# A change to a kernel

A Trainium2 kernel in raw Bass. Each change is traced through the code before it is run; then its result is given, and at the end why.

## The inputs

From the reference program:

~~~python
D_MODEL = 1024
BATCH = 1
SEQ = 256
DEPTH = 1
EPS = 1e-6
NEG_INF = -1e30
FORCE_BONUS = 1e4
NSA_HEADS = 8
NSA_KV_GROUPS = 2
NSA_HPG = NSA_HEADS // NSA_KV_GROUPS
NSA_HEAD_DIM = 64
CMP_BLOCK = 32
CMP_STRIDE = 16
CMP_HIDDEN = 128
SEL_BLOCK = 64
SEL_TOPK = 16
N_LOCAL_FORCED = 2
WINDOW = 512
SEL_Q_CHUNK = 64
Q_BLOCK = 128
MLA_HEADS = 8
MLA_Q_LORA = 256
MLA_KV_LORA = 128
MLA_NOPE_DIM = 64
MLA_ROPE_DIM = 32
MLA_V_DIM = 64
ROPE_THETA = 10000.0
PEER_HEADS = 8
PEER_N_KEYS = 128
PEER_N_EXPERTS = PEER_N_KEYS * PEER_N_KEYS
PEER_QUERY_DIM = 256
PEER_TOPK = 16
PEER_TOKEN_CHUNK = 256
NSA_Q_W = NSA_HEADS * NSA_HEAD_DIM
NSA_KV_W = NSA_KV_GROUPS * NSA_HEAD_DIM
NSA_GATE_W = 3 * NSA_HEADS
MLA_OUT_W = MLA_HEADS * MLA_V_DIM
IN_SPLITS = (NSA_Q_W, NSA_KV_W, NSA_KV_W, NSA_KV_W, NSA_KV_W, NSA_KV_W, NSA_KV_W, NSA_GATE_W,
             MLA_Q_LORA, MLA_KV_LORA, MLA_ROPE_DIM, D_MODEL, D_MODEL)
IN_WIDTH = sum(IN_SPLITS)
~~~

The reference program's inputs, by name, type and shape:

~~~text
x: float32 [1, 256, 1024]
positions: int32 [1, 256]
norm1_g: float32 [1, 1024]
w_in: float32 [1, 1024, 3768]
nsa_cmp_pos_k: float32 [1, 32, 64]
nsa_cmp_w1_k: float32 [1, 2048, 128]
nsa_cmp_w2_k: float32 [1, 128, 64]
nsa_cmp_pos_v: float32 [1, 32, 64]
nsa_cmp_w1_v: float32 [1, 2048, 128]
nsa_cmp_w2_v: float32 [1, 128, 64]
mla_q_norm_g: float32 [1, 256]
mla_kv_norm_g: float32 [1, 128]
mla_w_uq: float32 [1, 256, 768]
mla_w_ukv: float32 [1, 128, 1024]
w_branch_nsa: float32 [1, 512, 1024]
w_branch_mla: float32 [1, 512, 1024]
w_out: float32 [1, 1024, 1024]
norm2_g: float32 [1, 1024]
peer_w_query: float32 [1, 1024, 2048]
peer_sub_keys_1: float32 [1, 128, 128]
peer_sub_keys_2: float32 [1, 128, 128]
peer_expert_down: float32 [1, 16384, 1024]
peer_expert_up: float32 [1, 16384, 1024]
norm_f_g: float32 [1024]
~~~

## The kernel

This version passes the check below. Parts that the changes do not touch are left out, as marked.

~~~python
from contextlib import ExitStack
import numpy as np
import concourse.bass as bass
from concourse import mybir
F32 = mybir.dt.float32
U32 = mybir.dt.uint32
I32 = mybir.dt.int32
ALU = mybir.AluOpType
ACT = mybir.ActivationFunctionType
AXX = mybir.AxisListType.X
P = 128
DM = 1024
TOK = 256
NT = TOK // P
KC = DM // P
HD = 64
NH = 8
# ... lines 18 to 20 left out
NK = 128
TOP = 16
EPS = 1e-6
NEG = -1e30
LOWEST = -3e38
GELU_C = 0.044715
GELU_S = float(np.sqrt(2.0 / np.pi))
RING = 8
SLOTS = TOP
# ... lines 30 to 40 stand in the diff
CHUNKS = [(C_CQ, MLA_W), (C_KCMP, 512), (C_KWIN, 280), (0, 512)] + [(C_GN + 512 * c, 512) for c in range(4)]
CHUNK_UNITS = (2, 7, 10, 14)
class Steps:
    def __init__(self, eng, sem):
        self.eng, self.sem, self.n, self.turn = eng, sem, 0, 0
    def link(self, ins):
        ins.then_inc(self.sem, 1)
        self.n += 1
        self.eng.wait_ge(self.sem, self.turn + self.n)
    def mark(self, ins):
        ins.then_inc(self.sem, 1)
        self.n += 1
    def wait(self):
# ... lines 54 to 68 stand in the diff
        def sb(name, words, dt=F32):
            return ctx.enter_context(nc.sbuf_tensor(name, [P, words], dt))
        def sem(name):
            return ctx.enter_context(nc.semaphore(name))
        region_q = sb("region_q", 16384)
        region_w = sb("region_w", 16384)
# ... lines 75 to 85 left out
        stat = sb("stat", 64)
        io16 = sb("io16", 16)
        o_mla1 = sb("o_mla1", 512)
        banks = [ctx.enter_context(nc.psum_tensor(f"bank{i}", [P, 512], F32)) for i in range(4)]
# ... lines 90 to 92 left out
        def view(t, at, *dims):
            n = int(np.prod(dims))
            v = t[:, at:at + n]
            if len(dims) == 2:
                return v.rearrange("p (a b) -> p a b", a=dims[0])
            if len(dims) == 3:
                return v.rearrange("p (a b c) -> p a b c", a=dims[0], b=dims[1])
            return v
        xs = view(x_sb, 0, 2, 1024)
        gt = view(gates, 0, 2, 2048)
        xTv = view(xT, 0, 8, 256)
        gfb = view(xT, 0, 1024)
        oTv = view(oT, 0, 8, 256)
# ... lines 106 to 110 left out
        at = [8192]
# ... lines 112 to 126 left out
        wq = view(region_q, 0, KC, 2048)
# ... lines 128 to 130 left out
        at[0] = 4096
# ... lines 132 to 146 left out
        at[0] = 2 * NH * QKW + NH * 2 * HD
# ... lines 148 to 151 left out
        pos_row = in_w(2, 16)
        assert at[0] <= 4096
        fold = sb("fold", 32)[:, :]
# ... lines 155 to 162 stand in the diff
            at[0] += int(np.prod(dims))
            return v
        qT = in_b(4, 256)
        keyT = [in_b(256) for _ in range(2)]
# ... lines 167 to 181 left out
        at[0] = 0
        q_tok = in_b(256)
        q_T = in_b(256)
        top_v = in_b(2, TOP)
        top_if = in_b(2, TOP)
        scrap = in_b(256)
        cand = in_b(256)
        scrap2 = in_b(256)
        hot = in_b(512)
        ts_v = in_b(TOP)
# ... lines 192 to 198 stand in the diff
        assert at[0] <= 5376
        top_i = sb("top_i", 32, U32)
        pos_i = sb("pos_i", 16, U32)
        ab_i = sb("ab_i", 32, U32)
        chosen = sb("chosen", STEPS * TOP, U32)
# ... lines 204 to 207 left out
        win0_in = [sem(f"win0_in{k}") for k in range(KC)]
# ... lines 209 to 242 left out
        y_mm, y_used, merged = sem("y_mm"), sem("y_used"), sem("merged")
        wo_half = sem("wo_half")
        mg_mm, mg_cp, wo_mm, h_ready = sem("mg_mm"), sem("mg_cp"), sem("wo_mm"), sem("h_ready")
        ssq2, xt2_mm, xt2_cp, back_mm = sem("ssq2"), sem("xt2_mm"), sem("xt2_cp"), sem("back_mm")
        q_mm, q_cp, qt_mm, qt_cp, key_mm = (sem(n) for n in ("q_mm", "q_cp", "qt_mm", "qt_cp", "key_mm"))
        qd_cp, added = sem("qd_cp"), sem("added")
        keys_read, top_ready, exp_ready, soft_ready = (sem(n) for n in ("keys_read", "top_ready", "exp_ready", "soft_ready"))
        chosen_ready, best_ready = sem("chosen_ready"), sem("best_ready")
        dn_in = [sem(f"dn_in{r}") for r in range(RING)]
        up_in = [sem(f"up_in{r}") for r in range(RING)]
        dn_used, up_used = sem("dn_used"), sem("up_used")
        poly_ready, tanh_ready, cof_ready, diag_ready = (sem(n) for n in ("poly_ready", "tanh_ready", "cof_ready", "diag_ready"))
        xn_in = sem("xn_in")
        hy_ready, ssq3, out_ready, out_sem = sem("hy_ready"), sem("ssq3"), sem("out_ready"), sem("out_sem")
        half_used, hg_ready, out_act = sem("half_used"), sem("hg_ready"), sem("out_act")
        own_dve, own_act, own_pool = sem("own_dve"), sem("own_act"), sem("own_pool")
        UNITS = [(kind, t, j) for kind in ("sel", "win", "mla") for t in range(2) for j in range(4)]
# ... lines 260 to 275 left out
            return banks[6 + q % 2][:, 0:256]
        def view_trig_in(v):
            return v[:, 3:5, :].rearrange("p c (t f) -> p c t f", t=2)
# ... lines 279 to 291 stand in the diff
            return table[:, bass.ds(s * TOP + ranks.start, ranks.stop - ranks.start)]
        def of_slot(table, s, k):
            return table[:, bass.ds(s * TOP + k, 1)]
# ... lines 295 to 297 left out
        tok_rows = [slice(t * P, (t + 1) * P) for t in range(2)]
# ... lines 299 to 301 left out
        def out1(half):
            return gt[:, 1, DM + half * 512:DM + (half + 1) * 512]
        first_qT = [banks[6][:, 0:P], banks[7][:, 256:256 + P]]
        RSTD, GELU_C2, GELU_S1, HALF = 18, 36, 38, 40
        def per_token(what, t):
# ... lines 307 to 317 stand in the diff
            def load_chunk(c):
                c0, n = CHUNKS[c]
                if c == 0:
                    for k in range(KC):
# ... lines 322 to 392 left out
        def _(pool):
# ... lines 394 to 482 left out
            def rstd_h(t):
# ... lines 484 to 488 left out
                pool.tensor_scalar(out=per_token(GELU_C2, t), in0=of_h, scalar1=of_h, scalar2=GELU_C, op0=ALU.mult, op1=ALU.mult).then_inc(rstd2, 1)
                pool.tensor_scalar(out=per_token(GELU_S1, t), in0=of_h, scalar1=GELU_S, scalar2=None, op0=ALU.mult).then_inc(rstd2, 1)
                pool.tensor_scalar(out=per_token(HALF, t), in0=of_h, scalar1=0.5, scalar2=None, op0=ALU.mult).then_inc(rstd2, 1)
            rstd_h(0)
            def gather(row, arrived, table, k, s):
                pool.indirect_dma_start(
                    out=row, out_offset=None, in_=table,
                    in_offset=bass.IndirectOffsetOnAxis(ap=of_slot(chosen, s, k), axis=0)).then_inc(arrived, 16)
            def down(n):
                s, k = n // SLOTS, n % SLOTS
                if n == 0:
                    pool.wait_ge(best_ready, 1)
                elif n == 1:
                    pool.wait_ge(chosen_ready, 1)
                elif 0 < s < 2 and k % 8 == 0 or n == 8:
# ... lines 504 to 550 stand in the diff
        @block.scalar
        def _(act):
            own = Steps(act, own_act)
            def copy(out_, in_, scale=1.0):
                return act.activation(out_, in_, ACT.Copy, scale=scale)
            for t in range(2):
                act.wait_ge(x_in[t], 16)
                act.activation(gt[:, t, DM + 512:2 * DM], xs[:, t, 512:DM], ACT.Square, scale=float(DM ** -0.5),
                               accum_out=stat[:, 12 + t:13 + t]).then_inc(ssq[t], 1)
            for t in range(2):
                act.wait_ge(rstd1, t + 1)
                copy(gt[:, t, 512:DM], xs[:, t, 512:DM], stat[:, 2 + t:3 + t]).then_inc(xn_act, 1)
# ... lines 563 to 578 left out
            for t in range(2):
                act.activation(rope[:, t, 0:8, :], mla_tok[:, t, 0:256].rearrange("p (a b) -> p a b", a=8), ACT.Square,
                               accum_out=stat[:, 4 + 2 * t:5 + 2 * t]).then_inc(ssq_mla, 1)
                act.activation(rope[:, t, 8:12, :], mla_tok[:, t, 256:384].rearrange("p (a b) -> p a b", a=4), ACT.Square,
                               accum_out=stat[:, 5 + 2 * t:6 + 2 * t]).then_inc(ssq_mla, 1)
# ... lines 584 to 663 left out
            def mergedT_copy(t):
                for half in range(2):
                    act.wait_ge(mg_mm, 2 * t + half + 1)
                    copy(xTv[:, 4 * half:4 * half + 4, tok_rows[t]],
                         banks[mg_bank(t, half)][:, :].rearrange("p (a b) -> p a b", a=4), 0.5).then_inc(mg_cp, 1)
            def square_h(t):
                for half in range(2):
                    act.wait_ge(h_ready, 2 * t + half + 1)
                    at_sum = 32 + 2 * t + half
                    act.activation(mla_gate(t, half), xs[:, t, cols[half]], ACT.Square, accum_out=stat[:, at_sum:at_sum + 1]).then_inc(ssq2, 1)
            def scaledT_copy(t):
                act.wait_ge(g2_in, 16)
                for half in range(2):
# ... lines 677 to 680 left out
                    last.then_inc(xt2_cp, 1)
            def back_copy():
                for half in range(2):
                    act.wait_ge(back_mm, half + 1)
                    own.mark(copy(xn1[:, cols[half]], banks[xt2_bank(1, half)][:, :]))
            def fill_xn1():
                own.wait()
                act.wait_ge(dn_used, NH * SLOTS)
                for half in range(2):
                    copy(xn_ps[:, cols[half]], xn1[:, cols[half]]).then_inc(xn_in, 1)
            def first_query_copy():
                act.wait_ge(q_mm, 1)
                copy(q_T[:, 0:P], first_qT[0]).then_inc(qt_cp, 1)
            def query_copy(p):
                act.wait_ge(q_mm, p + 2)
                copy(q_tok, banks[6][:, 0:256]).then_inc(q_cp, 1)
            def queryT_copy(p):
                act.wait_ge(qt_mm, p)
                copy(q_T, banks[6][:, 256:512]).then_inc(qt_cp, 1)
            def softmax_exp(p):
# ... lines 701 to 751 stand in the diff
            act.wait_ge(hg_ready, 1)
            act.wait_ge(rstd3, 2)
            copy(out1(1), out1(1), stat[:, 27:28]).then_inc(out_act, 1)
        @block.vector
        def _(dve):
# ... lines 757 to 762 left out
            def normedT_copy(t, half):
                dve.wait_ge(xt_mm, 2 * t + half + 1)
                dve.tensor_tensor(out=xTv[:, 4 * half:4 * half + 4, tok_rows[t]],
                                  in0=banks[xt_bank(t, half)][:, :].rearrange("p (a b) -> p a b", a=4),
                                  in1=bc(g1c[:, 4 * half:4 * half + 1], [[1, 4], [0, P]]), op=ALU.mult).then_inc(xt_cp, 1)
# ... lines 768 to 964 left out
            def gated(t, n):
                dve.wait_ge(y_mm, 4 * t + n + 1)
                part = gt[:, t, n * 512:(n + 1) * 512]
                dve.scalar_tensor_tensor(out=part, in0=part, scalar=1.0, in1=banks[y_bank(t, n)][:, :], op0=ALU.add,
                                         op1=ALU.mult).then_inc(y_used, 1)
# ... lines 970 to 973 left out
            def residual(t, half):
                dve.wait_ge(wo_mm, 2 * t + half + 1)
                dve.wait_ge(x_back[t], 16)
                part = xs[:, t, cols[half]]
                dve.tensor_tensor(out=part, in0=part, in1=banks[wo_bank(t, half)][:, :], op=ALU.add).then_inc(h_ready, 1)
# ... lines 979 to 1015 left out
            def decode(p, ranks, shift):
# ... lines 1017 to 1022 left out
                own.wait()
                own.mark(dve.tensor_copy(ab3[1], ab3[0]))
                yield
                own.wait()
# ... lines 1027 to 1030 left out
                own.wait()
                own.mark(dve.tensor_tensor(out=hot4, in0=hot4, in1=bc(top_if[:, 0, 0:1], [[TOP, 2], [0, 8], [1, n]]), op=ALU.mult))
                yield
                own.wait()
                own.mark(dve.tensor_reduce(out=r12[:, :, ranks], in_=hot4, axis=AXX, op=ALU.add))
                yield
                own.wait()
                if p == 0:
                    ranks = slice(max(ranks.start, 1), ranks.stop)
# ... lines 1040 to 1076 stand in the diff
                own.wait()
                for half in range(2):
                    own.mark(dve.max(top_v[:, half, rest], left[half]))
                yield
                own.wait()
# ... lines 1082 to 1086 left out
                own.wait()
                dve.tensor_copy(top_if[:, :, rest], top_i3[:, :, rest]).then_inc(keys_read, 1)
                own.mark(dve.match_replace(scrap2, ts_v[:, best], cand, LOWEST))
                yield
                own.wait()
                own.mark(dve.max(ts_v[:, rest], scrap2))
                yield
                own.wait()
# ... lines 1095 to 1100 left out
            def choose(p, t):
# ... lines 1102 to 1116 left out
                own.wait()
                yield
                own.mark(dve.tensor_copy(ab_f.rearrange("p a b -> p (a b)"), ab_i[:, :]))
                own.wait()
# ... lines 1121 to 1124 left out
                own.wait()
# ... lines 1126 to 1128 left out
                own.wait()
                yield
                own.mark(dve.tensor_reduce(out=r12.rearrange("p h a -> p (h a)"), in_=hot.rearrange("p (q b) -> p q b", b=TOP), axis=AXX, op=ALU.add))
                own.wait()
                yield
# ... lines 1134 to 1160 stand in the diff
            def add_row(k, at=slice(0, DM)):
                arrived, count = up_landed(LAST * SLOTS + k)
                dve.wait_ge(arrived, count)
                return dve.scalar_tensor_tensor(out=xs[:, 1, at], in0=up_row(LAST * SLOTS + k, at), scalar=of_slot(cof, LAST, k),
                                                in1=xs[:, 1, at], op0=ALU.mult, op1=ALU.add)
            def norm_f(t, at=slice(0, DM)):
                dve.scalar_tensor_tensor(out=xs[:, t, at], in0=xs[:, t, at], scalar=stat[:, 26 + t:27 + t], in1=gfb[:, at],
# ... lines 1168 to 1222 stand in the diff
            def turns(first, last, t):
                behind = own.n
                with dve.Fori(first, last) as i:
                    own.turn = (i - first) * OWN_TURN
# ... lines 1227 to 1233 stand in the diff
            turn(NH, 1, 1, 1)
            dve.wait_ge(up_used, NH * SLOTS)
            own.mark(add_y(0, 0))
            own.mark(add_y(0, 1))
            own.wait()
            dve.engine_nop().then_inc(hy_ready, 1)
            turns(NH + 1, LAST - 1, 1)
            dve.wait_ge(gf_in, 16)
# ... lines 1242 to 1255 stand in the diff
            dve.wait_ge(added, 1)
            dve.wait_ge(up_used, LAST * SLOTS + len(WEIGHED))
            link(add_y(1, 1))
            for k in HALVED:
                link(add_row(k, cols[1]))
            dve.tensor_tensor_reduce(out=gt[:, 1, cols[1]], in0=xs[:, 1, cols[1]], in1=xs[:, 1, cols[1]], scale=1.0 / DM, scalar=EPS,
                                     op0=ALU.mult, op1=ALU.add, accum_out=stat[:, 29:30]).then_inc(ssq3, 1)
            dve.tensor_tensor(out=out1(1), in0=xs[:, 1, cols[1]], in1=gfb[:, cols[1]], op=ALU.mult).then_inc(hg_ready, 1)
            dve.wait_ge(ssq3, 3)
# ... lines 1265 to 1269 left out
        def _(pe):
            idn = ident[:, :]
            def mm(out_, lhsT, rhs, start=True, stop=True):
                return pe.matmul(out_, lhsT, rhs, start=start, stop=stop)
# ... lines 1274 to 1446 left out
            def turn(n):
                t = UNITS[n][1]
                pe.wait_ge(p_ready, 2 * n + 2)
                if n >= 2:
                    pe.wait_ge(pt_cp, n - 1)
                elif n == 1:
                    pe.wait_ge(ptc_cp, 2)
                for e in range(2):
                    for c in range(t + 1):
                        at_ = (e * (t + 1) + c) * P
                        last = tr(banks[2 + n % 2][:, at_:at_ + P], P_sb[n % 2][:, e, c * P:(c + 1) * P])
                last.then_inc(pt_mm, 1)
# ... lines 1459 to 1504 left out
            def branch_part(t, n, ks):
# ... lines 1506 to 1509 left out
                if 3 in ks:
                    last.then_inc(y_mm, 1)
# ... lines 1512 to 1514 left out
            def mergedT(t, half):
                if t == 0:
                    pe.wait_ge(merged, half + 1)
                else:
                    pe.wait_ge(y_used, 7 + half)
                for k in range(4):
                    to, at_ = banks[mg_bank(t, half)][:, k * P:(k + 1) * P], (4 * half + k) * P
                    if t == 0:
                        last = tr(to, gt[:, 0, at_:at_ + P])
                    else:
                        mm(to, gt[:, 1, at_:at_ + P], idn, True, False)
# ... lines 1526 to 1537 stand in the diff
                for k in range(4):
                    last = tr(banks[xt2_bank(t, half)][:, k * P:(k + 1) * P], xs[:, t, (4 * half + k) * P:(4 * half + k + 1) * P])
                last.then_inc(xt2_mm, 1)
            def back(t, signal):
                pe.wait_ge(xt2_cp, 2 * t + 2)
                for half in range(2):
                    for k in range(4):
                        last = tr(banks[xt2_bank(t, half)][:, k * P:(k + 1) * P], oTv[:, 4 * half + k, tok_rows[t]])
                    last.then_inc(signal, 1)
            def first_query(d, half):
                pe.wait_ge(xt2_cp, half + 1)
                for k in range(4 * half, 4 * half + 4):
# ... lines 1550 to 1564 stand in the diff
                for half in range(2):
                    last = tr(banks[6][:, 256 + half * P:256 + (half + 1) * P], q_tok[:, half * P:(half + 1) * P])
                last.then_inc(qt_mm, 1)
            def key_scores(p):
                pe.wait_ge(qt_cp, p + 1)
                if not isinstance(p, int) or p > 0:
                    pe.wait_ge(keys_read, p)
                for half in range(2):
                    last = mm(banks[7][:, half * P:(half + 1) * P], q_T[:, half * P:(half + 1) * P], skT[:, half * P:(half + 1) * P])
                last.then_inc(key_mm, 1)
            def weigh(k, s, start=False, stop=(), nth=None):
                pe.wait_ge(diag_ready, s * SLOTS + (k if nth is None else nth) + 1)
                n = s * SLOTS + k
                arrived, count = up_landed(n)
                pe.wait_ge(arrived, count)
                for half in range(2):
                    last = mm(banks[expert_bank(s, half)][:, :], diag[:, k, :], up_row(n, cols[half]), start, half in stop)
                last.then_inc(up_used, 1)
            def weigh_half(k, nth, stop):
                pe.wait_ge(diag_ready, LAST * SLOTS + nth + 1)
                n = LAST * SLOTS + k
                arrived, count = up_landed(n)
# ... lines 1587 to 1614 left out
            first_query(0, 1)
            first_query(1, 1)
            pe.wait_ge(qd_cp, 1)
# ... lines 1618 to 1689 stand in the diff
                weigh(k, LAST, stop=(1,) if k == WEIGHED[-1] else (), nth=nth)
            for nth, k in enumerate(HALVED):
                last = weigh_half(k, len(WEIGHED) + nth, stop=k == HALVED[-1])
# ... lines 1693 to 1717 left out
~~~

## The check

Each version is built for the chip and then run in the instruction-level simulator with its race detector on. The run must end, and the outputs must be finite and agree with the reference within bounds. A version can fail by a data race, a semaphore race, a deadlock, NaN or inf, wrong values, a read of memory that it has not written, or a refusal by the build. The simulator fills memory that was never written with NaN and refuses most reads of bytes that still belong to an earlier tile.

## Change 1, to the kernel above

~~~diff
--- before.py
+++ after.py
@@ -30,11 +30,13 @@
 STEPS = 2 * NH
 LAST = STEPS - 1
 DIAGS = SLOTS
-LAG = 5
-ADDED = (1, 3, 5, 7, 9, 11)
+FOUR = 4
+LEAD = 6
+EARLY = 2 * SLOTS
+ADDED = (11,)
 HALVED = (13, 14, 15)
 WEIGHED = [k for k in range(SLOTS) if k not in ADDED + HALVED]
-TAIL = STEPS * SLOTS - SLOTS - LAG
+WEIGHED_OR_HALVED = [k for k in range(SLOTS) if k not in ADDED]
 C_KCMP, C_VCMP, C_KSEL, C_VSEL, C_KWIN, C_VWIN, C_GATE, C_CQ, C_GN = (
     512, 640, 768, 896, 1024, 1152, 1280, 1304, 1720)
 MLA_W = 416
@@ -54,15 +56,17 @@
         self.eng.wait_ge(self.sem, self.turn + self.n)
 def bc(ap, dims):
     return bass.AP(ap.tensor, ap.offset, [list(ap.ap[0])] + [list(d) for d in dims])
-def up_place(n):
-    if n < TAIL:
-        return False, n % RING, n // RING + 1
-    i = n - TAIL
-    turn, i = i // (2 * RING), i % (2 * RING)
-    if i % 2:
-        return True, i // 2, STEPS * SLOTS // RING + 1 + turn
-    slot = (TAIL + i // 2) % RING
-    return False, slot, (TAIL + i // 2) // RING + 1 + turn
+def dn_place(n):
+    if n < EARLY:
+        return n % FOUR, n // FOUR + 1
+    slot, turn = n % RING, (n - EARLY) // RING + 1
+    return slot, turn + (EARLY // FOUR if slot < FOUR else 0)
+def dn_before(n):
+    if n < EARLY:
+        return n - FOUR if n >= FOUR else None
+    if n < EARLY + RING:
+        return EARLY - FOUR + n % RING if n % RING < FOUR else None
+    return n - RING
 def block_program(nc, a, out):
     ctx = ExitStack()
     with ctx:
@@ -155,8 +159,8 @@
         w2kd, w2v, hvrep = sb("w2kd", P)[:, :], sb("w2v", HD)[:, :], sb("hvrep", P)[:, :]
         cmpw = view(sb("cmpw", 320), 0, 5, 64)
         ring_dn = [gates[:, 0:1024], gates[:, 1024:2048], dn_spare[:, :], view(pool_bd, 5376, 1024)]
-        ring_dn += [view(region_w, 1024 * r, 1024) for r in range(4)]
-        ring_up = view(region_w, 4096, RING, 1024)
+        ring_dn += [view(region_w, 8192 + 1024 * r, 1024) for r in range(4)]
+        ring_up = view(region_w, 0, RING, 1024)
         at[0] = 0
         def in_b(*dims):
             v = view(pool_bd, at[0], *dims)
@@ -192,7 +196,7 @@
         ab_f = in_b(2, TOP)
         r12 = in_b(2, TOP)
         soft, cof = (in_b(STEPS * TOP) for _ in range(2))
-        hdn, dots = in_b(TOP), in_b(TOP)
+        hdn = in_b(TOP)
         gel = in_b(3, TOP)
         diag = in_b(DIAGS, P)
         d_stat = in_b(16)
@@ -279,13 +283,13 @@
         def xt_bank(t, half):
             return ((2, 3), (0, 1))[t][half]
         def mg_bank(t, half):
-            return ((4, 5), (0, 1))[t][half]
+            return ((4, 5), (2, 3))[t][half]
         def xt2_bank(t, half):
             return ((4, 5), (2, 3))[t][half]
         def wo_bank(t, half):
             return 2 + half
         def y_bank(t, n):
-            return ((4, 6, 7, 5), (0, 1, 2, 3))[t][n]
+            return ((4, 6, 7, 5), (2, 3, 2, 3))[t][n]
         def tile_of(s):
             return s // NH
         def of_step(table, s, ranks=slice(0, TOP)):
@@ -307,11 +311,11 @@
             return stat[:, what + t:what + t + 1]
         cols = [slice(half * 512, (half + 1) * 512) for half in range(2)]
         def up_row(n, at=slice(0, DM)):
-            low, slot, _ = up_place(n)
-            return ring_dn[slot][:, at] if low else ring_up[:, slot, at]
+            return ring_up[:, n % RING, at]
         def up_landed(n):
-            low, slot, count = up_place(n)
-            return (dn_in if low else up_in)[slot], 16 * count
+            return up_in[n % RING], 16 * (n // RING + 1)
+        def four(q):
+            return slice(FOUR * q, FOUR * q + FOUR)
         block = ctx.enter_context(nc.Block())
         @block.sync
         def _(sp):
@@ -504,47 +508,31 @@
                     pool.wait_ge(chosen_ready, n // 8 + 1)
                 elif k == 0:
                     pool.wait_ge(chosen_ready, s + 3)
-                if n >= RING:
-                    pool.wait_ge(dn_used, n - RING + 1)
-                gather(ring_dn[k % RING], dn_in[k % RING], a["expert_down"], k, s)
+                slot, before = dn_place(n)[0], dn_before(n)
+                if before is not None:
+                    pool.wait_ge(dn_used, before + 1)
+                else:
+                    if slot >= FOUR:
+                        pool.wait_ge(wo_half, 1)
+                gather(ring_dn[slot], dn_in[slot], a["expert_down"], k, s)
             def up(n):
                 s, k = n // SLOTS, n % SLOTS
-                low, slot, turn = up_place(n)
-                if n >= TAIL + 2 * RING:
-                    pool.wait_ge(up_used, n - 2 * RING + 1)
-                elif low:
-                    pool.wait_ge(dn_used, (STEPS - 1) * SLOTS + RING + slot + 1)
-                elif n >= TAIL:
-                    pool.wait_ge(up_used, TAIL - RING + (n - TAIL) // 2 + 1)
-                elif n >= RING:
+                if n >= RING:
                     pool.wait_ge(up_used, n - RING + 1)
+                elif n in (0, FOUR):
+                    pool.wait_ge(y_mm, 6 + 2 * (n // FOUR))
                 gather(up_row(n), up_landed(n)[0], a["expert_up"], k, s)
-            for n in range(13):
-                if n == RING // 2:
-                    pool.wait_ge(y_mm, 6)
+            for n in range(LEAD + 1):
                 down(n)
-            pool.wait_ge(y_mm, 8)
-            for n in range(4):
-                up(n)
-                down(13 + n)
-            for n in range(17, 20):
-                down(n)
-            pool.wait_ge(wo_half, 1)
-            for n in range(4, RING):
-                up(n)
-                down(16 + n)
-            done = 16 + RING
-            for n in range(RING, STEPS * SLOTS):
-                if n == SLOTS:
+            for n in range(STEPS * SLOTS):
+                if n == 4 * SLOTS:
                     rstd_h(1)
                 if n == 10 * SLOTS:
                     pool.wait_ge(ssq3, 1)
                     rstd(stat[:, 26:27], stat[:, 24:25], DM).then_inc(rstd3, 1)
                 up(n)
-                for _ in range(2):
-                    if done <= n + SLOTS + LAG and done < STEPS * SLOTS:
-                        down(done)
-                        done += 1
+                if n + LEAD + 1 < STEPS * SLOTS:
+                    down(n + LEAD + 1)
             pool.wait_ge(ssq3, 3)
             own.link(pool.tensor_tensor(out=stat[:, 27:28], in0=stat[:, 28:29], in1=stat[:, 29:30], op=ALU.add))
             pool.tensor_tensor(out=stat[:, 27:28], in0=stat[:, 27:28], in1=stat[:, 63:64], op=ALU.pow).then_inc(rstd3, 1)
@@ -701,51 +689,56 @@
                 act.wait_ge(top_ready, p + 1)
                 act.activation(of_step(soft, p), ts_v, ACT.Exp, bias=d_stat[:, 0:1], scale=per_token(RSTD, tile_of(p)),
                                accum_out=d_stat[:, 1:2]).then_inc(exp_ready, 1)
-            def gelu_tanh(s):
-                act.wait_ge(poly_ready, s + 1)
-                act.activation(gel[:, 1, :], gel[:, 0, :], ACT.Tanh, scale=per_token(GELU_S1, tile_of(s))).then_inc(tanh_ready, 1)
+            def gelu_tanh(s, q):
+                act.wait_ge(poly_ready, FOUR * s + q + 1)
+                act.activation(gel[:, 1, four(q)], gel[:, 0, four(q)], ACT.Tanh, scale=per_token(GELU_S1, tile_of(s))).then_inc(tanh_ready, 1)
             def diagonal(k, s):
-                if k == 0:
-                    act.wait_ge(cof_ready, s + 1)
+                act.wait_ge(cof_ready, FOUR * s + k // FOUR + 1)
                 if s > 0:
                     act.wait_ge(up_used, (s - 1) * SLOTS + k + 1)
                 act.activation(diag[:, k, :], ident[:, :], ACT.Copy, scale=of_slot(cof, s, k)).then_inc(diag_ready, 1)
             mergedT_copy(0)
             square_h(0)
             first_query_copy()
-            softmax_exp(0)
             query_copy(1)
             queryT_copy(1)
-            mergedT_copy(1)
-            softmax_exp(1)
-            query_copy(2)
-            queryT_copy(2)
-            gelu_tanh(0)
+            softmax_exp(0)
             for s in range(LAST):
-                for k in range(SLOTS):
-                    if s == NH - 4 and k == SLOTS - 1:
+                for q in range(FOUR):
+                    gelu_tanh(s, q)
+                    if s == NH - 1 and q == FOUR - 1:
+                        fill_xn1()
+                    for k in range(FOUR * q, FOUR * q + FOUR):
+                        diagonal(k, s)
+                    if s == 0 and q == 0:
+                        query_copy(2)
+                    if s == 0 and q == 1:
+                        queryT_copy(2)
+                    if s == 0 and q == 2:
+                        mergedT_copy(1)
+                        softmax_exp(1)
+                    if s == 1 and q == 0:
+                        softmax_exp(2)
+                    if s == NH // 2 and q == 0:
                         scaledT_copy(1)
+                    if s == NH // 2 and q == 1:
                         back_copy()
-                    diagonal(k, s)
-                if s == 0:
-                    query_copy(3)
-                    queryT_copy(3)
-                    square_h(1)
-                if s == NH + 1:
-                    act.wait_ge(hy_ready, 1)
-                    act.activation(gt[:, 1, 0:DM], xs[:, 0, :], ACT.Square, accum_out=stat[:, 24:25]).then_inc(ssq3, 1)
-                if s + 2 < STEPS:
-                    softmax_exp(s + 2)
-                if s + 4 < STEPS:
-                    query_copy(s + 4)
-                    queryT_copy(s + 4)
-                gelu_tanh(s + 1)
-                if s + 1 == NH - 1:
-                    fill_xn1()
-            for k in WEIGHED:
-                diagonal(k, LAST)
-            for nth, k in enumerate(HALVED):
-                diagonal(k, LAST)
+                    if s == 2 and q == 2:
+                        square_h(1)
+                    if s == NH + 1 and q == 0:
+                        act.wait_ge(hy_ready, 1)
+                        act.activation(gt[:, 1, 0:DM], xs[:, 0, :], ACT.Square, accum_out=stat[:, 24:25]).then_inc(ssq3, 1)
+                    if q == 1 and s + 3 < STEPS:
+                        query_copy(s + 3)
+                    if q == 2 and s + 3 < STEPS:
+                        queryT_copy(s + 3)
+                    if q == 3 and 1 <= s < STEPS - 2:
+                        softmax_exp(s + 2)
+            for q in range(FOUR):
+                gelu_tanh(LAST, q)
+                for k in range(FOUR * q, FOUR * q + FOUR):
+                    if k not in ADDED:
+                        diagonal(k, LAST)
             act.wait_ge(half_used, 1)
             act.activation(gt[:, 1, cols[0]], banks[expert_bank(LAST, 0)][:, :], ACT.Square, scale=float(DM ** -0.5),
                            accum_out=stat[:, 28:29]).then_inc(ssq3, 1)
@@ -1040,37 +1033,42 @@
                 dve.scalar_tensor_tensor(out=of_step(chosen, p, ranks), in0=r12[:, 0, ranks], scalar=float(NK), in1=r12[:, 1, ranks],
                                          op0=ALU.mult, op1=ALU.add).then_inc(chosen_ready, 1)
                 yield
-            def choose_by_eight(p):
+            def choose_best(p):
+                best = slice(0, 8)
+                keys = [banks[7][:, half * NK:(half + 1) * NK] for half in range(2)]
+                index = [top_i[:, half * TOP:(half + 1) * TOP] for half in range(2)]
+                top_i3 = top_i[:, :].rearrange("p (a b) -> p a b", a=2)
+                dve.wait_ge(key_mm, p + 1)
+                for half in range(2):
+                    own.mark(dve.max(top_v[:, half, best], keys[half]))
+                yield
+                own.wait()
+                few = cand[:, 0:64]
+                own.mark(dve.tensor_tensor(out=few.rearrange("p (a b) -> p a b", a=8), in0=bc(top_v[:, 0, 0:1], [[1, 8], [0, 8]]),
+                                           in1=bc(top_v[:, 1, 0:1], [[0, 8], [1, 8]]), op=ALU.add))
+                for half in range(2):
+                    own.mark(dve.max_index(index[half][:, best], top_v[:, half, best], keys[half]))
+                yield
+                own.wait()
+                if p > 0:
+                    dve.wait_ge(exp_ready, p)
+                own.mark(dve.tensor_copy(top_if[:, :, best], top_i3[:, :, best]))
+                own.mark(dve.max(ts_v[:, best], few))
+                yield
+                own.wait()
+                own.mark(dve.max_index(pos_i[:, best], ts_v[:, best], few))
+                if p == 0:
+                    dve.scalar_tensor_tensor(out=chosen[:, 0:1], in0=top_if[:, 0, 0:1], scalar=float(NK), in1=top_if[:, 1, 0:1],
+                                             op0=ALU.mult, op1=ALU.add).then_inc(best_ready, 1)
+                yield
+                own.wait()
+                yield from decode(p, best, 3)
+            def choose_rest(p):
                 best, rest = slice(0, 8), slice(8, 16)
                 keys = [banks[7][:, half * NK:(half + 1) * NK] for half in range(2)]
                 left = [scrap[:, half * NK:(half + 1) * NK] for half in range(2)]
                 index = [top_i[:, half * TOP:(half + 1) * TOP] for half in range(2)]
                 top_i3 = top_i[:, :].rearrange("p (a b) -> p a b", a=2)
-                dve.wait_ge(key_mm, p + 1)
-                for half in range(2):
-                    own.mark(dve.max(top_v[:, half, best], keys[half]))
-                yield
-                own.wait()
-                few = cand[:, 0:64]
-                own.mark(dve.tensor_tensor(out=few.rearrange("p (a b) -> p a b", a=8), in0=bc(top_v[:, 0, 0:1], [[1, 8], [0, 8]]),
-                                           in1=bc(top_v[:, 1, 0:1], [[0, 8], [1, 8]]), op=ALU.add))
-                for half in range(2):
-                    own.mark(dve.max_index(index[half][:, best], top_v[:, half, best], keys[half]))
-                yield
-                own.wait()
-                if p > 0:
-                    dve.wait_ge(exp_ready, p)
-                own.mark(dve.tensor_copy(top_if[:, :, best], top_i3[:, :, best]))
-                own.mark(dve.max(ts_v[:, best], few))
-                yield
-                own.wait()
-                own.mark(dve.max_index(pos_i[:, best], ts_v[:, best], few))
-                if p == 0:
-                    dve.scalar_tensor_tensor(out=chosen[:, 0:1], in0=top_if[:, 0, 0:1], scalar=float(NK), in1=top_if[:, 1, 0:1],
-                                             op0=ALU.mult, op1=ALU.add).then_inc(best_ready, 1)
-                yield
-                own.wait()
-                yield from decode(p, best, 3)
                 for half in range(2):
                     own.mark(dve.match_replace(left[half], top_v[:, half, best], keys[half], LOWEST))
                 yield
@@ -1134,27 +1132,42 @@
                 dve.scalar_tensor_tensor(out=of_step(chosen, p), in0=r12[:, 0, :], scalar=float(NK), in1=r12[:, 1, :],
                                          op0=ALU.mult, op1=ALU.add).then_inc(chosen_ready, 1)
                 yield
-            AHEAD = 7
-            OWN_TURN = 27
+            AHEAD = 12
+            OWN_TURN = 32
             def softmax(p, t):
                 dve.wait_ge(exp_ready, p + 1)
                 link(dve.reciprocal(d_stat[:, 2:3], d_stat[:, 1:2]))
                 own.mark(dve.tensor_scalar(out=of_step(soft, p), in0=of_step(soft, p), scalar1=d_stat[:, 2:3],
                                            scalar2=per_token(HALF, t), op0=ALU.mult, op1=ALU.mult))
             def dot(k, s):
-                dve.wait_ge(dn_in[k % RING], (2 * s + k // RING + 1) * 16)
-                row = ring_dn[k % RING]
+                if isinstance(s, int):
+                    slot, count = dn_place(s * SLOTS + k)
+                else:
+                    slot, count = k % RING, 2 * s + k // RING + 1 + (FOUR if k % RING < FOUR else -FOUR)
+                dve.wait_ge(dn_in[slot], count * 16)
+                row = ring_dn[slot]
                 dve.tensor_tensor_reduce(out=row, in0=xn_ps[:, :], in1=row, scale=1.0, scalar=0.0,
                                          op0=ALU.mult, op1=ALU.add, accum_out=hdn[:, k:k + 1]).then_inc(dn_used, 1)
-            def polynomial(s, t):
-                dve.wait_ge(dn_used, (s + 1) * SLOTS)
-                link(dve.tensor_copy(dots, hdn))
-                link(dve.scalar_tensor_tensor(out=gel[:, 0, :], in0=dots, scalar=per_token(GELU_C2, t), in1=dots, op0=ALU.mult, op1=ALU.mult))
-                dve.scalar_tensor_tensor(out=gel[:, 0, :], in0=gel[:, 0, :], scalar=1.0, in1=dots, op0=ALU.add, op1=ALU.mult).then_inc(poly_ready, 1)
-            def coefficients(s):
-                dve.wait_ge(tanh_ready, s + 1)
-                link(dve.scalar_tensor_tensor(out=gel[:, 2, :], in0=gel[:, 1, :], scalar=1.0, in1=dots, op0=ALU.add, op1=ALU.mult))
-                dve.tensor_tensor(out=of_step(cof, s), in0=gel[:, 2, :], in1=of_step(soft, s), op=ALU.mult).then_inc(cof_ready, 1)
+            def polynomial(s, q, t):
+                h = hdn[:, four(q)]
+                dve.wait_ge(dn_used, s * SLOTS + FOUR * (q + 1))
+                link(dve.scalar_tensor_tensor(out=gel[:, 0, four(q)], in0=h, scalar=per_token(GELU_C2, t), in1=h, op0=ALU.mult, op1=ALU.mult))
+                dve.scalar_tensor_tensor(out=gel[:, 0, four(q)], in0=gel[:, 0, four(q)], scalar=1.0, in1=h, op0=ALU.add, op1=ALU.mult).then_inc(poly_ready, 1)
+            def coefficients(s, q):
+                dve.wait_ge(tanh_ready, FOUR * s + q + 1)
+                link(dve.scalar_tensor_tensor(out=gel[:, 2, four(q)], in0=gel[:, 1, four(q)], scalar=1.0, in1=hdn[:, four(q)], op0=ALU.add, op1=ALU.mult))
+                dve.tensor_tensor(out=of_step(cof, s, four(q)), in0=gel[:, 2, four(q)], in1=of_step(soft, s, four(q)), op=ALU.mult).then_inc(cof_ready, 1)
+            def pick(k, s, t, soft=None):
+                dot(k, s)
+                if soft is not None:
+                    softmax(*soft)
+                if k == 0:
+                    if not isinstance(s, int) or s > 0:
+                        coefficients(s - 1, FOUR - 1)
+                elif k % FOUR == 0:
+                    coefficients(s, k // FOUR - 1)
+                if k % FOUR == FOUR - 1:
+                    polynomial(s, k // FOUR, t)
             def add_y(t, half):
                 part = xs[:, t, cols[half]]
                 return dve.tensor_tensor(out=part, in0=part, in1=banks[2 * t + half][:, :], op=ALU.add)
@@ -1168,55 +1181,48 @@
                                          op0=ALU.mult, op1=ALU.mult).then_inc(out_ready, 1)
             dve.wait_ge(q_mm, 2)
             dve.tensor_copy(q_T[:, P:2 * P], first_qT[1]).then_inc(qd_cp, 1)
-            for _ in choose_by_eight(0):
+            for _ in choose_best(0):
                 pass
-            for n in range(2):
-                gated(1, n)
-            picking = None
+            picking = choose_rest(0)
             dve.wait_ge(xn_in, 2)
-            for s in range(2):
-                for k in range(SLOTS):
-                    dot(k, s)
-                    if s == 1 and k == 0:
-                        coefficients(0)
-                        softmax(1, 0)
-                        for half in range(2):
-                            residual(1, half)
-                        picking = choose(2, 0)
-                        next(picking)
-                    if s == 0 and k in (3, 5):
-                        half = (k - 3) // 2
-                        gated(1, 2 + half)
-                    if s == 0 and k == 5:
-                        softmax(0, 0)
-                        picking = choose_by_eight(1)
-                    if s == 1 and k == SLOTS - AHEAD:
-                        picking = choose(3, 0)
-                        next(picking)
-                    if picking is not None:
-                        next(picking, None)
-                        if k < SLOTS - AHEAD or s == 0:
-                            next(picking, None)
-                        if s == 0 and k < 9:
-                            next(picking, None)
-                    if s == 0 and k == SLOTS - 1:
-                        for _ in picking:
-                            pass
-                polynomial(s, 0)
-            def begin(s, t, picking=()):
+            for k in range(SLOTS):
+                pick(k, 0, 0, (0, 0) if k == 4 else None)
+                if k < 2:
+                    gated(1, k)
+                if k in (4, 5):
+                    gated(1, k - 2)
+                if k == 3 or k == 8 or k == 11:
+                    for _ in picking:
+                        pass
+                if k == 3:
+                    picking = choose_best(1)
+                if k == 8:
+                    picking = choose_rest(1)
+                if k == 11:
+                    picking = choose(2, 0)
+                if k != 11:
+                    next(picking, None)
+                    next(picking, None)
+                if k in (0, 1, 2, 6, 7, 8, 9, 10):
+                    next(picking, None)
+            for k in range(FOUR):
+                pick(k, 1, 0, (1, 0) if k == 2 else None)
+                next(picking, None)
+                next(picking, None)
+            for _ in picking:
+                pass
+            def begin(s, t, picking):
                 for k in range(SLOTS - AHEAD):
-                    dot(k, s)
-                    if k == 0:
-                        coefficients(s - 1)
-                        softmax(s, t)
+                    pick(k, s, t)
                     next(picking, None)
+                for _ in picking:
+                    pass
             def turn(s, t, t_next, t_choice):
                 picking = choose(s + 2, t_choice)
                 next(picking)
                 for k in range(SLOTS - AHEAD, SLOTS):
-                    dot(k, s)
-                    next(picking, None)
-                polynomial(s, t)
+                    pick(k, s, t, (s + 1, t_next) if k == 7 else None)
+                    next(picking)
                 if t_next != t:
                     dve.wait_ge(xn_in, 4)
                 begin(s + 1, t_next, picking)
@@ -1227,7 +1233,9 @@
                     turn(i, t, t, t)
                 assert own.n == behind + OWN_TURN, own.n - behind
                 own.turn, own.n = 0, behind + OWN_TURN * (last - first)
-            begin(2, 0, picking)
+            turn(1, 0, 0, 0)
+            for half in range(2):
+                residual(1, half)
             turns(2, NH - 2, 0)
             turn(NH - 2, 0, 0, 1)
             turn(NH - 1, 0, 1, 1)
@@ -1242,14 +1250,11 @@
             dve.wait_ge(rstd3, 1)
             norm_f(0)
             for k in range(SLOTS - AHEAD, SLOTS):
-                dot(k, LAST - 1)
-            polynomial(LAST - 1, 1)
-            begin(LAST, 1, iter(()))
-            for k in range(SLOTS - AHEAD, SLOTS):
-                dot(k, LAST)
-            polynomial(LAST, 1)
-            coefficients(LAST)
-            dve.wait_ge(cof_ready, LAST + 1)
+                pick(k, LAST - 1, 1, (LAST, 1) if k == 7 else None)
+            for k in range(SLOTS):
+                pick(k, LAST, 1)
+            coefficients(LAST, FOUR - 1)
+            dve.wait_ge(cof_ready, FOUR * STEPS)
             for k in ADDED[:-1]:
                 link(add_row(k))
             add_row(ADDED[-1]).then_inc(added, 1)
@@ -1526,12 +1531,12 @@
                         last = mm(to, gt[:, 1, DM + at_:DM + at_ + P], idn, False, True)
                 last.then_inc(mg_mm, 1)
             def w_out_part(t, half, ks):
-                pe.wait_ge(mg_cp, 2 * t + max(ks) // 4 + 1)
+                pe.wait_ge(mg_cp, 2 * t + (2 if t == 1 else max(ks) // 4 + 1))
                 for k in ks:
                     last = mm(banks[wo_bank(t, half)][:, :], xTv[:, k, tok_rows[t]], wo[:, k, half * 512:(half + 1) * 512], k == 0, k == KC - 1)
                 if KC - 1 in ks:
                     last.then_inc(wo_mm, 1)
-                elif t == 1 and half == 1:
+                elif t == 1 and half == 1 and KC // 2 - 1 in ks:
                     last.then_inc(wo_half, 1)
             def hiddenT(t, half):
                 pe.wait_ge(h_ready, 2 * t + half + 1)
@@ -1550,15 +1555,13 @@
                     last = mm(first_qT[d], wq[:, k, d * P:(d + 1) * P], oTv[:, k, tok_rows[0]], k == 0, k == KC - 1)
                 if half == 1:
                     last.then_inc(q_mm, 1)
-            def query(p):
-                t, head = tile_of(p), p % NH
-                if p == 1:
-                    pe.wait_ge(qt_cp, 1)
-                else:
+            def query_part(p, t, head, ks):
+                if ks.start == 0:
                     pe.wait_ge(q_cp, p - 1)
-                for k in range(KC):
-                    last = mm(banks[6][:, 0:256], oTv[:, k, tok_rows[t]], wq[:, k, head * 256:(head + 1) * 256], k == 0, k == KC - 1)
-                last.then_inc(q_mm, 1)
+                for k in ks:
+                    last = mm(banks[6][:, 0:256], oTv[:, k, tok_rows[t]], wq[:, k, bass.ds(head * 256, 256)], k == 0, k == KC - 1)
+                if ks.stop == KC:
+                    last.then_inc(q_mm, 1)
             def queryT(p):
                 pe.wait_ge(q_cp, p)
                 pe.wait_ge(qt_cp, p)
@@ -1618,72 +1621,86 @@
             key_scores(0)
             back(0, xn_in)
             branch(1, 0)
+            pe.wait_ge(qt_cp, 1)
+            query_part(1, 0, 1, range(KC))
             branch(1, 1)
-            query(1)
+            queryT(1)
+            pe.wait_ge(y_used, 5)
             branch(1, 2)
-            queryT(1)
+            key_scores(1)
+            pe.wait_ge(y_used, 6)
             branch(1, 3)
-            key_scores(1)
-            for half in range(2):
-                mergedT(1, half)
-            for ks in (range(4), range(4, 8)):
-                for half in range(2):
-                    w_out_part(1, half, ks)
             pe.wait_ge(wq_in, 16)
-            query(2)
-            queryT(2)
-            key_scores(2)
+            THIRDS = (range(0, 3), range(3, 6), range(6, KC))
             def weigh_turn(t, k, s):
                 pe.wait_ge(diag_ready, s * SLOTS + k + 1)
                 pe.wait_ge(up_in[k % RING], (2 * s + k // RING + 1) * 16)
                 for half in range(2):
                     last = mm(banks[2 * t + half][:, :], diag[:, k, :], ring_up[:, k % RING, cols[half]], False, False)
                 last.then_inc(up_used, 1)
-            def query_turn(t, head, p):
-                pe.wait_ge(xt2_cp, 2 * t + 2)
-                pe.wait_ge(q_cp, p - 1)
-                for k in range(KC):
-                    last = mm(banks[6][:, 0:256], oTv[:, k, tok_rows[t]], wq[:, k, bass.ds(head * 256, 256)], k == 0, k == KC - 1)
-                last.then_inc(q_mm, 1)
-            def step_turn(t, s, ask=None, ahead=0):
+            def queries(k, s, ask):
+                if ask is not None:
+                    if 5 <= k <= 7:
+                        if k == 5:
+                            pe.wait_ge(xt2_cp, 2 * ask + 2)
+                        query_part(s + 3, ask, s + 3 - NH * ask, THIRDS[k - 5])
+                    if k == 9:
+                        queryT(s + 3)
+                    if k == 13:
+                        key_scores(s + 3)
+            def step_turn(t, s, ask, ahead):
                 for n in range(SLOTS):
                     k = (n + ahead) % SLOTS
                     at_step = s - 1 if n + ahead < 0 else s + 1 if n + ahead >= SLOTS else s
                     weigh_turn(t, k, at_step)
-                    if ask is not None:
-                        if k == 5:
-                            query_turn(ask, s + 4 - NH * ask, s + 4)
-                        if k == 6:
-                            queryT(s + 4)
-                        if k == 12:
-                            key_scores(s + 4)
+                    queries(k, s, ask)
+            for k in range(SLOTS):
+                weigh(k, 0, start=k == 0)
+                if k <= 2:
+                    query_part(2, 0, 2, THIRDS[k])
+                if k == 4:
+                    queryT(2)
+                if k == 6:
+                    key_scores(2)
+                if k in (8, 10):
+                    mergedT(1, (k - 8) // 2)
+                if k == 12:
+                    w_out_part(1, 0, range(0, 1))
+                if k >= 14:
+                    w_out_part(1, 0, range(k - 13, k - 12))
+                queries(k, 0, 0)
             for k in range(SLOTS - 1):
-                weigh(k, 0, start=k == 0)
-                if k == 1:
-                    query(3)
-                if k == 2:
-                    queryT(3)
-                if k == 3:
-                    key_scores(3)
-                if k == 5:
-                    query(4)
-                if k == 6:
-                    queryT(4)
-                if k == 12:
-                    key_scores(4)
-            with pe.Fori(1, 4) as i:
+                weigh(k, 1)
+                if k == 0:
+                    w_out_part(1, 0, range(3, 4))
+                if 1 <= k <= 4:
+                    w_out_part(1, 1, range(k - 1, k))
+                if k == 8:
+                    w_out_part(1, 0, range(4, 5))
+                if 10 <= k <= 11:
+                    w_out_part(1, 0, (range(5, 6), range(6, 8))[k - 10])
+                if k in (12, 14):
+                    w_out_part(1, 1, range(k - 8, k - 6))
+                queries(k, 1, 0)
+            with pe.Fori(2, 4) as i:
                 step_turn(0, i, ask=0, ahead=-1)
-            for half in range(2):
-                hiddenT(1, half)
-            back(1, back_mm)
-            with pe.Fori(4, NH) as i:
+            weigh(SLOTS - 1, 3)
+            for k in range(SLOTS - 1):
+                weigh(k, 4)
+                if k <= 1:
+                    hiddenT(1, k)
+                if k == 4:
+                    back(1, back_mm)
+                queries(k, 4, 0)
+            with pe.Fori(5, NH) as i:
                 step_turn(0, i, ask=1, ahead=-1)
             weigh(SLOTS - 1, NH - 1, stop=(0, 1))
             weigh(0, NH, start=True)
-            with pe.Fori(NH, NH + 4) as i:
+            with pe.Fori(NH, NH + 5) as i:
                 step_turn(1, i, ask=1, ahead=1)
-            with pe.Fori(NH + 4, LAST - 1) as i:
-                step_turn(1, i, ahead=1)
+            for k in range(1, SLOTS):
+                weigh(k, NH + 5)
+            weigh(0, LAST - 1)
             for k in range(1, SLOTS):
                 weigh(k, LAST - 1)
             for nth, k in enumerate(WEIGHED):
~~~

### Trace

1. Diff, in order.
- Constants: LEAD 6, EARLY 32, ADDED (11,), so WEIGHED is 0..10 and 12. `dn_place`/`dn_before` replace `up_place`.
- region_w: up ring at words 0..8191, down slots 4..7 at 8192..12287. `dots` dropped.
- `mg_bank(1)` becomes (2,3) and `y_bank(1)` becomes (2,3,2,3).
- Pool: down runs 7 rows ahead of up.
- ACT: tanh and diagonals by quarters; copies, exps and squares re-placed.
- DVE: `choose_by_eight` split, `pick`, OWN_TURN 32, AHEAD 12.
- PE: `wo_half` condition, query in thirds, tile 1's merge and w_out interleaved with steps 0 and 1.

2. Down ring. n=0..31 use slot n%4, count n//4+1, reaching 8. n=32 gives slot 0, count 1+8=9; n=36 gives slot 4, count 1. In `dot` under a loop, s=2, k=0: 4+0+1+4=9; k=4: 4+0+1-4=1; k=15 (n=47, slot 7): 4+1+1-4=2, and (47-32)//8+1=2. They agree. `dn_before(32)`=28, the last early use of slot 0; `dn_before(40)`=32. Every reuse waits for the dot that released the row.

3. Are the moved rings free? Formerly words 0..4095 waited `y_mm` 6, words 4096..8191 waited `y_mm` 8, and 8192..12287 waited `wo_half`. Now `elif n in (0, FOUR)` waits 6 for up 0..3 and 8 for up 4..7; downs 36..39 wait `wo_half`. The same bytes keep the same gates.

4. `wo_half`: tile 1 half 0 runs chunks 0,1,2 at step 0 k=12,14,15 and chunk 3 at step 1 k=0; half 1 runs chunks 0..3 at step 1 k=1..4. Only the piece with chunk 3 of half 1 increments, after all eight first-half uses. Down 36 follows up 29, which needs `up_used` 22. PE passes k=4 of step 1 needing up rows only through 20 and down rows only through 24, so no cycle exists.

5. Banks 2,3. `branch(1,2)` waits `y_used` 5, `branch(1,3)` waits 6; `mergedT(1,half)` waits 7+half, after gated 2 and 3 read those banks. `w_out_part` waits `mg_cp` 4 for tile 1, so both copies are out. Experts of tile 0 use banks 0,1. The residual reads precede `hiddenT(1)` through `h_ready`. Tile 1's experts start at step 8, after `back_copy` in ACT order and the diagonals that follow it.

6. Does startup deadlock? DVE's pick 0 and 1 run gated(1,0) and gated(1,1), giving `y_used` 5 and 6. `choose_rest(0)` gives `keys_read` 1 at k=1 and is drained at k=3; PE's `key_scores(1)` then answers `choose_best(1)`. ACT's exp 0 precedes softmax at k=4. PE's `key_scores(2)` at k=6 needs `keys_read` 2, reached by DVE k=11, which needs no later PE work. ACT's `query_copy(3)` in quarter 1 waits for PE k=7, then `gelu_tanh(0, 2)` releases DVE pick 12. It moves.

7. Step 0 quarter 2: `mergedT_copy(1)` needs PE k=10, whose diagonals 8..11 precede it. Exp 1 then serves DVE's softmax at step 1 k=2. Step 1 quarter 0 runs exp 2 before DVE k=7 needs it. `choose(2)` is drained at step 1 k=3, and down 32 needs it only after up 25.

8. Are the quarters safe on reuse? `coefficients(s-1, 3)` runs in pick 0, after dot 0 has overwritten only hdn[0]; it reads hdn[12:16]. `d_stat[:,1:2]`: exp s+2 follows diagonals of quarter 3, which need a `cof_ready` issued after softmax(s+1). softmax's marks are covered by the next `link`, which waits on all of `own.n`.

9. OWN_TURN: formerly softmax 2, polynomial 2, coefficients 1, so 27 leaves 22 for `choose`. Now 4+4 links, 2 for softmax, plus 22 gives 32. The assertion holds. `next(picking)` has no default and needs 13 yields in `choose`; most of its body is left out, so that stays unjudged.

10. PE counts. Step 1 covers k=0..14, the loop 2..3 starts with row 15 of step 1, row 15 of 3 follows, then step 4, then 5..7. Tile 1: row 0 of 8, loop 8..12 ends with row 0 of 13, then 13 and 14. Query p=s+3 ends at 15 with s=12. LAST: ACT makes 15 diagonals in ascending k; WEIGHED uses counts 1..12, HALVED 13..15. `cof_ready` 64 is four per step.

11. Tile change: `fill_xn1` at s=7, q=3 follows `gelu_tanh(7,3)` and precedes diagonals needing pick 0 of step 8, so DVE's wait for `xn_in` 4 is met. `rstd_h(1)` at n=64 needs square_h(1) at s=2, whose residual follows begin(2); no cycle. Whatever waits on `rstd2` is left out.

12. Bank 6: does every query write follow the preceding transposed copy? In steady state, `key_scores` at k=13 waits `qt_cp` before the next query at k=5. At startup, `queryT(2)` is at k=4 and `query_part(3, ...)` starts at k=5, while `key_scores(2)` comes at k=6. On ACT that part waits only for `q_cp` 2 and diagonal 6; ACT's `queryT_copy(2)` comes after diagonal 7. So PE's writes to columns 0..255 are not semaphore-ordered against ACT's read of columns 256..511 of the same bank. The Trainium skill on PSUM says any two engines in one bank and quadrant at once collide, whatever the columns.

13. Would they meet in time? ACT is released by `qt_mm` 2 and copies 256 columns, with at most diagonals 5..7 in front. PE after that same signal first runs weigh(5), two 512-column matmuls, and only then the query. The skill's ScalarE rate puts the copy near half a microsecond, and fp32 weigh matmuls likely outlast it, though nothing guarantees so. The bytes are disjoint, so no value is harmed.

14. The certain checks close: ring counts, region_w gates, `own` totals and progress. The riskiest new access is query 3's first third in bank 6, closed by no line but separated by weigh(5) in likely timing. If bank sharing is judged by order alone, it would be a data race. A pass is slightly likelier.

Verdict before the run: it passes the check (chance of passing: 60 in 100).

### Result

The version failed with a data race.

~~~text
PsumBankConflict: PSUM bank conflict (core 0): Activation READ(bank6) and the earlier PE WRITE(bank6) both use PSUM bank 6, partitions 0-31, and nothing orders them: the earlier instruction is PE instruction #661 and engine Activation is only synchronized with PE instructions through #656.
Prior Instruction I-6677 :  PE Matmult out=[dt.float32@bank6_set:[[512, 128], [1, 256]]] in=[dt.float32@region_q_set+4864:[[16384, 128], [1, 256]], dt.float32@oT_set+512:[[2048, 128], [1, 128]]] start_tensor_calc=False stop_tensor_calc=False tile_size=(128, 128) tile_position=(0, 0) 
Current Instruction I-2868 : ACT Activation wait:S[qt_mm]>=2 out=[dt.float32@pool_bd_set+256:[[6400, 128], [1, 256]]] in=[dt.float32@bank6_set+256:[[512, 128], [1, 256]], 0, 1, 0] func=ActivationFunctionType.Copy  update:S[qt_cp]++1
~~~

## Trying a fix

Step 12 found it: PE #661 is a matmul of `query_part(3, ...)` into bank6, and the reader waiting for `qt_mm` 2 is `queryT_copy(2)`, ordered only after PE #656. The query must wait for `qt_cp` p, since copy p-1 raises the count to p.

~~~diff
--- before.py
+++ after.py
@@ -1559,4 +1559,5 @@
                 if ks.start == 0:
                     pe.wait_ge(q_cp, p - 1)
+                    pe.wait_ge(qt_cp, p)
                 for k in ks:
                     last = mm(banks[6][:, 0:256], oTv[:, k, tok_rows[t]], wq[:, k, bass.ds(head * 256, 256)], k == 0, k == KC - 1)
~~~

For query 3 the wait needs `qt_cp` 3, which `queryT_copy(2)` supplies after diagonals 4 to 7. Those need DVE pick 8 and down row 8, issued before `up(2)`, so no cycle appears. `key_scores(2)` would demand the same count one row later. For other queries the preceding `key_scores` already waited for it. No total changes. What remains is a later race or a stall in left-out lines that this stop concealed. Chance of passing: 74 in 100.

The patched version passed the check.

The run confirms that the wait for `qt_cp` p supplies the missing order and that nothing stalls; the patched version was not run on a chip. The patch cures the fault. It gives up the overlap of query 3's first third with `queryT_copy(2)`, and `weigh(6, 0)` now also stands behind that copy. For the other queries the wait repeats one already made in `key_scores`. Placing the first third of query 3 behind `key_scores(2)`, as the old order did, would also supply the order; that was not run.

## Why change 1 failed

The rule is in the Trainium skill's PSUM page: two engines on one bank and quadrant at once collide even at disjoint columns; an error is raised and colliding reads mostly return wrong data. Before the change, `key_scores(2)`, which waits `qt_cp` 3, preceded `query(3)` and so ordered its writes after the copy. Now it comes at k=6, after the first third.

The trace in hindsight. Step 12 found the exact pair and cited the right rule; its "diagonal 6" is loose, since `weigh(5, 0)` waits `diag_ready` 6, which is diagonal 5 in the numbering that the step uses for diagonal 7. Step 13 then went wrong: "fp32 weigh matmuls likely outlast it" put timing in place of an order, and "The bytes are disjoint, so no value is harmed" contradicts the rule cited one step earlier. Step 14 weighed the missing order as only a possible fault and forecast a pass, though the check includes a race detector.

The timing was also unsupported. `weigh(5, 0)` is released by diagonal 5, after which ACT still has diagonals 6 and 7 in front of the copy, so the query can well begin first. No fp32 matmul time was established.

Comparing the waits ahead of `query(3)` in the old order with those ahead of its first third would have settled it. The ring counts, `wo_half`, and the 32 of `OWN_TURN` did not stand in the way of the patched version's pass.

To carry over. When matmul work is interleaved anew, check for each PSUM bank and quadrant, not each column range, that a semaphore wait still separates the accesses of two engines, here PE's next write from ACT's last read. Where that wait sat in a call that moved, here `key_scores`, look for it again in the new order; likely timing does not replace it.
